# A change to a kernel

A Trainium2 kernel in raw Bass. Each change is traced through the code before it is run; then its result is given, and at the end why.

## The inputs

From the reference program:

~~~python
D_MODEL = 1024
BATCH = 1
SEQ = 512
DEPTH = 1
HEAD_DIM = 64
N_HEADS_SB = 8
N_HEADS_FOX = 8
D_SB = N_HEADS_SB * HEAD_DIM
D_FOX = N_HEADS_FOX * HEAD_DIM
D_FF = 2816
CONV_WIDTH = 3
Q_BLOCK = 128
LN_EPS = 1e-5
DEEPNORM_ALPHA = (2.0 * DEPTH) ** 0.25
DEEPNORM_BETA = (8.0 * DEPTH) ** -0.25
FORGET_BIAS_MEAN = 3.0
SPLIT_SIZES = (D_SB, D_SB, D_SB, D_FOX, D_FOX, D_FOX, N_HEADS_FOX, D_MODEL, D_MODEL)
SPLIT_POINTS = tuple(int(v) for v in np.cumsum(SPLIT_SIZES)[:-1])
N_IN = int(sum(SPLIT_SIZES))
kernel_name = 'hybrid_stickbreak_fox_convglu_deepnorm'
_drawn_inputs = setup_inputs
def setup_inputs(seed: int = 0) -> dict:
    key = jax.random.key(seed)
    ks = jax.random.split(key, 16)
    f32 = jnp.float32
    x = jax.random.normal(ks[0], (BATCH, SEQ, D_MODEL), f32)
    col_scale = np.ones((N_IN,), np.float32)
    bounds = (0,) + SPLIT_POINTS + (N_IN,)
    for idx in (2, 5):
        col_scale[bounds[idx]:bounds[idx + 1]] = DEEPNORM_BETA
    bias_offset = np.zeros((N_IN,), np.float32)
    bias_offset[bounds[6]:bounds[7]] = FORGET_BIAS_MEAN
    w_in = jax.random.normal(ks[1], (DEPTH, D_MODEL, N_IN), f32) * D_MODEL ** -0.5 * jnp.asarray(col_scale)
    b_in = 0.02 * jax.random.normal(ks[2], (DEPTH, N_IN), f32) + jnp.asarray(bias_offset)
    w_proj_sb = jax.random.normal(ks[3], (DEPTH, D_SB, D_MODEL), f32) * D_SB ** -0.5 * DEEPNORM_BETA
    w_proj_fox = jax.random.normal(ks[4], (DEPTH, D_FOX, D_MODEL), f32) * D_FOX ** -0.5 * DEEPNORM_BETA
    w_out = jax.random.normal(ks[5], (DEPTH, D_MODEL, D_MODEL), f32) * D_MODEL ** -0.5 * DEEPNORM_BETA
    ln1_g = 1.0 + 0.02 * jax.random.normal(ks[6], (DEPTH, D_MODEL), f32)
    ln1_b = 0.02 * jax.random.normal(ks[7], (DEPTH, D_MODEL), f32)
    w_up = jax.random.normal(ks[8], (DEPTH, D_MODEL, 2 * D_FF), f32) * D_MODEL ** -0.5
    w_conv = jax.random.normal(ks[9], (DEPTH, CONV_WIDTH, D_FF), f32) * CONV_WIDTH ** -0.5
    b_conv = 0.02 * jax.random.normal(ks[10], (DEPTH, D_FF), f32)
    w_down = jax.random.normal(ks[11], (DEPTH, D_FF, D_MODEL), f32) * D_FF ** -0.5 * DEEPNORM_BETA
    ln2_g = 1.0 + 0.02 * jax.random.normal(ks[12], (DEPTH, D_MODEL), f32)
    ln2_b = 0.02 * jax.random.normal(ks[13], (DEPTH, D_MODEL), f32)
    return {'x': x, 'w_in': w_in, 'b_in': b_in, 'w_proj_sb': w_proj_sb,
            'w_proj_fox': w_proj_fox, 'w_out': w_out, 'ln1_g': ln1_g, 'ln1_b': ln1_b,
            'w_up': w_up, 'w_conv': w_conv, 'b_conv': b_conv, 'w_down': w_down,
            'ln2_g': ln2_g, 'ln2_b': ln2_b}
def setup_inputs(seed=0):
    import zlib
    import numpy as np
    out = dict(_drawn_inputs(seed))
    spreads = {}
    factors = {'ln1_b': 2.741, 'b_conv': 8.0, 'ln2_g': 2.892, 'ln2_b': 2.747}
    for name, (base, spread) in spreads.items():
        noise = np.random.default_rng([zlib.crc32(name.encode()), seed]).standard_normal(out[name].shape)
        drawn = base * np.exp(spread * noise) if base else spread * noise
        out[name] = __import__('jax').numpy.asarray(drawn.astype(out[name].dtype))
    for name, factor in factors.items():
        out[name] = (out[name] * factor).astype(out[name].dtype)
    return out
~~~

## The kernel

This version passes the check below. Parts that the changes do not touch are left out, as marked.

~~~python
import concourse.bass as bass
from concourse import mybir
from contextlib import ExitStack
P = 128
D_MODEL = 1024
SEQ = 512
HEAD_DIM = 64
D_SB = 512
D_FOX = 512
N_FORGET = 8
D_FF = 2816
CONV_WIDTH = 3
LN_EPS = 1e-5
ALPHA = 2.0 ** 0.25
KB = D_MODEL // P
SB = SEQ // P
FB = D_FF // P
# ... lines 18 to 24 left out
def fills_of_halves():
    fills, gate = [], 0
# ... lines 27 to 37 left out
FILLS = fills_of_halves()
# ... lines 39 to 49 left out
        last = fill_banks[-1][-1]
# ... lines 51 to 54 left out
FILL_BANKS, MIXED_BANKS = banks_of_halves()
QK_BLOCK = {(h // 2 + 1, index): FIRST[h] + k for h in range(HALVES) for k, (kind, index) in enumerate(FILLS[h])
            if kind == "qk"}
N_MERGE = FIRST[HALVES]
N_UP = N_MERGE + KB
N_DOWN = N_UP + 2 * FB
# ... lines 61 to 69 stand in the diff
COL_CW = COL_F + 1
COL_CB = COL_CW + CONV_WIDTH * FB
COL_SEL = COL_CB + FB
COL_MASK = COL_SEL + 6
N_COLS = COL_MASK + N_FORGET
# ... lines 75 to 78 left out
def layer(nc, xT, x_tok, w_stream, w_out, cols, rows, square, out):
    f32, f32r, bf16 = mybir.dt.float32, mybir.dt.float32r, mybir.dt.bfloat16
    ACT, ALU, AX = mybir.ActivationFunctionType, mybir.AluOpType, mybir.AxisListType
    ds = bass.ds
    K = 1024
    area_w = (nc.sbuf_base + 63) // 64 * 64
    area_x, area_o, area_g = area_w + 32 * K, area_w + 64 * K, area_w + 96 * K
    area_a, area_c = area_w + 128 * K, area_w + 198 * K
    assert area_c + 5952 + 4 * K <= nc.sbuf_usable_end
    def at(name, shape, dt, offset):
        return nc.alloc_sbuf_tensor_at(name, shape, dt, offset=offset)
    w_raw = at("w_raw", [P, W_SLOTS, 1024], f32, area_w)
    w_lo = at("w_lo", [P, W_SLOTS, 1024], f32r, area_w)
    w_hi = at("w_hi", [P, W_SLOTS, 1024], f32r, area_w + 16 * K)
# ... lines 93 to 143 left out
    wout_lo = at("wout_lo", [P, KB, D_MODEL], f32r, area_a + 32 * K)
    mg_t = at("mg_t", [P, 2, SEQ], f32, area_a + 64 * K)
    warm = at("warm", [P, SEQ], bf16, area_a)
    aT = at("aT", [P, FB, SEQ], f32, area_a)
    conv = at("conv", [P, 2, SEQ], f32, area_a + 44 * K)
    gelu = at("gelu", [P, 2, SEQ], f32, area_a + 48 * K)
    s_at = {m: area_x + 8 * K * (m - 1) for m in range(1, 5)}
# ... lines 151 to 160 stand in the diff
    ident = at("ident", [P, P], f32, area_c + 2048 + 576)
    ident_bf = at("ident_bf", [P, P], bf16, area_c + 2624 + 1536)
    mask_bf = at("mask_bf", [P, 2, P], bf16, area_c + 2624 + 1792)
    sb_mask = at("sb_mask", [P, 2, P], f32, area_c + 2624 + 512)
    fx_mask = at("fx_mask", [P, SEQ], f32, area_g + 26 * K)
    small = area_c + 2624 + 2816
# ... lines 167 to 179 left out
    def plain(ap):
        return ap.bitcast(f32)
    with ExitStack() as ctx:
        ps = ctx.enter_context(nc.psum_tensor("ps", [P, 8 * 512], f32))
# ... lines 184 to 186 left out
        def sem(name):
            return ctx.enter_context(nc.semaphore(name))
        raw_in = [sem(f"raw_in{i}") for i in range(W_SLOTS)]
# ... lines 190 to 198 left out
        hi_ready, lo_ready = sem("hi_ready"), sem("lo_ready")
        wout_hi_done, wout_split = sem("wout_hi_done"), sem("wout_split")
        block_done = sem("block_done")
# ... lines 202 to 230 left out
                                                                sem("ln_halved"), sem("ln_scale"))
        ln_gained, ln_done = sem("ln_gained"), sem("ln_done")
        x1_turned, x1_hi_done, x1_split = sem("x1_turned"), sem("x1_hi_done"), sem("x1_split")
        cv_biased, cv_one, cv_done, gelu_done = sem("cv_biased"), sem("cv_one"), sem("cv_done"), sem("gelu_done")
# ... lines 235 to 241 stand in the diff
        FREE_MERGE = 4
        FREE_ACT = 2
        block = ctx.enter_context(nc.Block())
        def rows_of(e):
            return slice(HEAD_DIM * e, HEAD_DIM * (e + 1))
# ... lines 247 to 251 left out
            r = rows_of(e)
            return (sb_q, sb_k, fx_q)[j][e][r, :] if j < 3 else k_bias_rows[r, e, :]
        def f_columns(tile, half_):
            return tile[:, N_F % 4, :].rearrange("p (k c) -> p k c", c=P)[:, :, HEAD_DIM * half_:HEAD_DIM * (half_ + 1)]
# ... lines 256 to 263 stand in the diff
            return f % W_SLOTS if f < FB - 1 else W_SLOTS
        @block.sync
        def _(sp):
            def load(n, slot):
                sp.dma_start(w_raw[:, slot, :], w_stream[ds(n, 1), :, :].rearrange("o p c -> p (o c)")
                             if not isinstance(n, int) else w_stream[n, :, :]).then_inc(raw_in[slot], 16)
            def load_x(k):
                sp.dma_start(xT_raw[:, k, :], xT[k, :, :]).then_inc(x_in[k], 16)
            sp.dma_start(xT_raw[:, 0, :], xT[0, :, :]).then_inc(x_in[0], 16)
            sp.dma_start(w_raw[:, 0, 0:512], w_stream[0, :, 0:512]).then_inc(first_in, 16)
            sp.dma_start(w_raw[:, 0, 512:1024], w_stream[0, :, 512:1024]).then_inc(raw_in[0], 16)
# ... lines 275 to 279 left out
            sp.dma_start(col[:], cols).then_inc(const_in, 16)
            sp.dma_start(ident[:], square[:, 0, :]).then_inc(const_in, 16)
            sp.dma_start(sq_raw[:], square).then_inc(const_in, 16)
            sp.dma_start(vb_row[:], rows[0, :].partition_broadcast(P)).then_inc(vb_in, 16)
            def load_row(r):
                sp.dma_start(ln_rows[:, r, :], rows[1 + r, :].partition_broadcast(P)).then_inc(row_in[r], 16)
            def load_when_free(n):
                sp.wait_ge(block_done, n - (W_SLOTS - 1))
                load(n, n % W_SLOTS)
            def stack(b):
                for e in range(2):
                    own, other = rows_of(e), other_rows(e)
                    q, k = (sb_q[e], sb_k[e]) if b == 0 else (fx_q[e], fx_k[e])
                    k_other = k_lo[own, :] if b == 0 else k_bias_rows[own, e, :]
                    sp.dma_start(plain(q[other, :]), plain(q[own, :])).then_inc(stack_in[b], 16)
                    sp.dma_start(plain(k[other, :]), plain(k_other)).then_inc(stack_in[b], 16)
            for n in range(W_SLOTS, N_PAIR + 3):
                load_when_free(n)
                if n == N_PAIR + 2:
                    sp.wait_ge(qk_split, 2)
                    stack(0)
            for h in range(HALVES):
                pair = (h + 1) // 2
                for k in range(len(FILLS[h])):
                    load_when_free(FIRST[h] + 3 + k)
                    if h == 0 and k == 0:
                        sp.wait_ge(qk_split, 4)
                        stack(1)
                    if h % 2 == 1 and h < TAIL and k >= 2:
                        sp.wait_ge(qk_split, pair * 4 + 2 * (k - 1))
                        stack(k - 2)
            load_when_free(N_MERGE + 3)
            sp.wait_ge(fx_mixed, HALVES)
            for k in range(KB):
                if k == 3:
                    sp.wait_ge(o_split[0], HALVES)
                    sp.wait_ge(o_split[1], HALVES)
                sp.dma_start(wout_raw[:, k, :], w_out[P * k:P * (k + 1), :]).then_inc(wout_in[k], 16)
                if k % 2 == 1:
                    load_when_free(N_MERGE + 4 + k // 2)
            for s in range(SB):
                load_when_free(N_UP + s)
                sp.wait_ge(merged, FREE_MERGE + 2 * s + 2)
                sp.dma_start(x1[:, s, :], x_tok[P * s:P * (s + 1), :]).then_inc(tok_in[s], 16)
# ... lines 324 to 333 stand in the diff
            for n in range(N_UP + 4 + 4 * n_loop, N_DOWN + 4):
                load_when_free(n)
            for r in range(2, 4):
                load_row(r)
            sp.wait_ge(block_done, N_DOWN)
            for k in range(RESIDENT):
                sp.dma_start(r_raw[:, k, :], w_stream[N_RESIDENT + k, :, :]).then_inc(last_in[k], 16)
            n_loop = (N_RESIDENT - N_DOWN - 4) // 4
            with sp.Fori(0, n_loop) as i:
                for j in range(4):
                    sp.wait_ge(block_done, 4 * i + (N_DOWN + 1 + j))
# ... lines 345 to 347 left out
            for s in range(SB):
                for half_ in range(2):
                    cs = slice(512 * half_, 512 * (half_ + 1))
                    sp.wait_ge(ln_done, 2 * (SB + s) + half_ + 1)
                    sp.dma_start(out[P * s:P * (s + 1), cs], x1[:, s, cs]).then_inc(stored, 16)
            sp.wait_ge(stored, 16 * 2 * SB)
        @block.gpsimd
        def _(pool):
            def low(n, slot):
                pool.wait_ge(hi_ready, n + 1)
                for half_ in range(2):
                    cs = slice(512 * half_, 512 * (half_ + 1))
                    lo = nc.gpsimd.tensor_tensor(w_lo[:, slot, cs], w_raw[:, slot, cs], plain(w_hi[:, slot, cs]),
                                                 ALU.subtract)
                lo.then_inc(lo_ready, 1)
            def v_low(pair):
                for b in range(2):
                    pool.wait_ge(v_hi_done, pair * 2 + (b + 1))
                    nc.gpsimd.tensor_tensor(v_parts[:, b, :, :, 1, :], v_of_pair(pair, b),
                                            plain(v_parts[:, b, :, :, 0, :]), ALU.subtract).then_inc(v_split, 1)
# ... lines 368 to 372 left out
            pool.wait_ge(hi_ready, N_F + 1)
            nc.gpsimd.tensor_tensor(f_columns(w_hi, 1), f_columns(w_raw, 1), plain(f_columns(w_hi, 0)),
                                    ALU.subtract).then_inc(lo_ready, 1)
# ... lines 376 to 385 left out
            with pool.Fori(0, 2) as i:
                for j in range(4):
                    d = 4 * i + j
                    low(4 * i + (N_MERGE + 2 + j), (N_MERGE + 2 + j) % 4)
                    pool.wait_ge(wout_hi_done, d + 1)
                    row_block = (slice(None), ds(d, 1))
                    nc.gpsimd.tensor_tensor(wout_lo[row_block].rearrange("p o c -> p (o c)"),
# ... lines 393 to 429 stand in the diff
                    low(4 * i + (first + j), (first + j) % 4)
            for n in range(first + 4 * n_loop, N_RESIDENT):
                low(n, n % 4)
            for k in range(RESIDENT):
                pool.wait_ge(hi_ready, N_RESIDENT + k + 1)
                nc.gpsimd.tensor_tensor(r_lo[:, k, :], r_raw[:, k, :], plain(r_hi[:, k, :]),
                                        ALU.subtract).then_inc(lo_ready, 1)
        @block.scalar
        def _(act):
# ... lines 439 to 442 left out
            def arrived(n, slot, turn):
                act.wait_ge(raw_in[slot], turn * 16 + 16)
            def high(n, slot, turn, used):
                arrived(n, slot, turn)
                if used is not None:
                    act.wait_ge(block_done, used)
                nc.scalar.activation(w_hi[:, slot, :], w_raw[:, slot, :], ACT.Copy).then_inc(hi_ready, 1)
            def high_in_order(n):
                high(n, n % 4, n // 4, n - 3 if n >= 4 else None)
            table(SET_LN_EXP)
            for k in range(KB):
                act.wait_ge(x_in[k], 16)
                nc.scalar.activation(xT_hi[:, k, :], xT_raw[:, k, :], ACT.Copy).then_inc(xhi_ready, 1)
# ... lines 456 to 459 left out
                nc.scalar.activation(w_hi[:, 0, 512:1024], w_raw[:, 0, 512:1024], ACT.Copy).then_inc(hi_ready, 1)
            arrived(N_F, N_F % 4, N_F // 4)
            act.wait_ge(block_done, N_F - 3)
            nc.scalar.activation(f_columns(w_hi, 0), f_columns(w_raw, 0), ACT.Copy).then_inc(hi_ready, 1)
            for n in range(N_F + 1, N_F + 4):
                high_in_order(n)
            act.wait_ge(block_done, N_F + 1)
            for e in range(2):
                nc.scalar.activation(f_swap[rows_of(e), :], ps[other_rows(e), 0:SEQ], ACT.Copy).then_inc(f_swapped, 1)
# ... lines 469 to 497 left out
            def read_fill(h, k):
                kind, index = FILLS[h][k]
# ... lines 500 to 510 left out
            def half(h):
# ... lines 512 to 554 left out
                for b, mixed in ((1, fx_mixed), (0, sb_mixed)):
                    place = 512 * MIXED_BANKS[h][b]
# ... lines 557 to 573 left out
            for d in range(KB):
                for b in range(2):
                    gate = g_all[:, d + KB * b, :]
                    nc.scalar.activation(gate, gate, ACT.Sigmoid).then_inc(gated, 1)
                high_in_order(N_MERGE + d + 3)
                act.wait_ge(wout_in[d], 16)
                nc.scalar.activation(wout_hi[:, d, :], wout_raw[:, d, :], ACT.Copy).then_inc(wout_hi_done, 1)
# ... lines 581 to 589 left out
            def x1_high(s):
                for half_ in range(2):
                    act.wait_ge(x1_turned, 2 * s + half_ + 1)
                    nc.scalar.activation(x1T_hi[:, 4 * half_:4 * half_ + 4, P * s:P * (s + 1)],
                                         bank(2 * s + half_).rearrange("p (k c) -> p k c", c=P),
                                         ACT.Copy).then_inc(x1_hi_done, 1)
# ... lines 596 to 601 left out
            def a_high(f, slot):
                act.wait_ge(act_ready, f + (FREE_ACT + 1))
                if not isinstance(f, int) or W_SLOTS <= f < FB - 1:
                    act.wait_ge(block_done, f + (N_DOWN - W_SLOTS + 1))
                nc.scalar.activation(a_hi[:, slot, :], aT[:, ds(f, 1), :].rearrange("p o c -> p (o c)"),
                                     ACT.Copy).then_inc(a_hi_done, 1)
            def gate_conv(f, j):
                act.wait_ge(act_ready, f + 1)
                nc.scalar.activation(conv[:, j, :], bank(2 * j), ACT.Identity,
                                     bias=col[:, ds(COL_CB + f, 1)],
                                     scale=col[:, ds(f * CONV_WIDTH + (COL_CW + CONV_WIDTH - 1), 1)]
                                     ).then_inc(cv_biased, 1)
            def gate_gelu(f, j):
                act.wait_ge(cv_done, f + 1)
                nc.scalar.activation(gelu[:, j, :], conv[:, j, :], ACT.Gelu).then_inc(gelu_done, 1)
            def plain_up(f):
                act.wait_ge(block_done, N_UP + 2 * f + 1)
                gate_conv(f, f % 2)
                gate_gelu(f, f % 2)
# ... lines 621 to 664 stand in the diff
            plain_up(0)
            x_sum_high(2)
            high_in_order(N_UP + 5)
            high_in_order(N_UP + 6)
            plain_up(1)
            x_sum_high(3)
            high_in_order(N_UP + 7)
            plain_up(2)
# ... lines 673 to 688 stand in the diff
            plain_up(FB - 2)
            high_in_order(N_DOWN + 1)
            high_in_order(N_DOWN + 2)
            plain_up(FB - 1)
            table(SET_LN_EXP)
# ... lines 694 to 696 left out
            n_loop = (N_RESIDENT - N_DOWN - 5) // 4
# ... lines 698 to 703 left out
            for k in range(RESIDENT):
                act.wait_ge(last_in[k], 16)
                nc.scalar.activation(r_hi[:, k, :], r_raw[:, k, :], ACT.Copy).then_inc(hi_ready, 1)
# ... lines 707 to 711 left out
        def _(dve):
# ... lines 713 to 716 left out
            nc.vector.tensor_copy(w_hi[:, 0, 0:512], w_raw[:, 0, 0:512]).then_inc(first_hi, 1)
# ... lines 718 to 768 left out
            def split_qk(j, m, read):
                dve.wait_ge(block_read, read)
                whole = qk_t[:, j % 2, :]
                halves = [(rows_of(e), e) for e in range(2)]
# ... lines 773 to 822 left out
            def half(h):
# ... lines 824 to 853 left out
                for b in (1, 0):
                    place = 512 * MIXED_BANKS[h][b]
# ... lines 856 to 887 left out
            def ln_add(s, k, half_, bank_):
                part = half_of(s, half_)
# ... lines 890 to 894 left out
            def ln_norm(s, k, gain):
# ... lines 896 to 898 left out
                nc.vector.tensor_scalar(ln_var[:], bn_mv[:, 1:2], LN_EPS, None, ALU.add).then_inc(ln_vared, 1)
                if s == 0:
                    dve.wait_ge(row_in[gain], 16)
                nc.vector.scalar_tensor_tensor(x1[:, s, :], x1[:, s, :], bn_mv[:, 0:1], ln_rows[:, gain, :],
                                               ALU.subtract, ALU.mult).then_inc(ln_gained, 1)
                dve.wait_ge(ln_vared, k + 1)
                dve.wait_ge(ln_rooted, k + 1)
                nc.vector.scalar_tensor_tensor(ln_nt[:], ln_r0[:], ln_r0[:], ln_var[:], ALU.mult,
                                               ALU.mult).then_inc(ln_newton, 1)
                dve.wait_ge(ln_newton, k + 1)
                nc.vector.tensor_scalar(ln_nt[:], ln_nt[:], -0.5, 1.5, ALU.mult, ALU.add).then_inc(ln_halved, 1)
                dve.wait_ge(ln_halved, k + 1)
                nc.vector.tensor_tensor(ln_r[:], ln_nt[:], ln_r0[:], ALU.mult).then_inc(ln_scale, 1)
# ... lines 912 to 915 left out
                for half_ in range(2):
                    part = half_of(s, half_)
                    nc.vector.scalar_tensor_tensor(part, part, ln_r[:],
                                                   ln_rows[:, gain + 1, 512 * half_:512 * (half_ + 1)],
                                                   ALU.mult, ALU.add).then_inc(ln_done, 1)
# ... lines 921 to 935 left out
            dve.sem_inc(act_ready, FREE_ACT)
            def taps(f, j):
                for t, (before, after) in ((1, (cv_biased, cv_one)), (2, (cv_one, cv_done))):
                    dve.wait_ge(before, f + 1)
                    nc.vector.scalar_tensor_tensor(
                        conv[:, j, t:SEQ], ps[:, 512 * 2 * j:512 * (2 * j + 1) - t],
                        col[:, ds(f * CONV_WIDTH + (COL_CW + CONV_WIDTH - 1 - t), 1)], conv[:, j, t:SEQ],
                        ALU.mult, ALU.add).then_inc(after, 1)
            def times_up(f, j, ready, count):
                dve.wait_ge(gelu_done, f + 1)
# ... lines 946 to 959 stand in the diff
            def blocks(ap):
                return ap.rearrange("p k (s c) -> p k s c", c=P)
            def turned(keys):
                banks = ps[:, 4 * 512:8 * 512].rearrange("p (s b k c) -> p b k s c", s=2, b=2, c=P)
                return banks[:, keys, :, :, :]
            def x_sum(m):
                hi = lambda keys, tokens=0: blocks(plain(x_quarter(x1T_hi, keys, tokens)))
# ... lines 967 to 975 left out
                    if done is s_summed:
                        dve.wait_ge(s_part, m)
                    nc.vector.tensor_tensor(whole, a, b, op).then_inc(done, 1)
            def x_sum_low(m):
# ... lines 980 to 1014 stand in the diff
                         a_hi[:, slot, :]).then_inc(a_split, 1)
            dve.wait_ge(x1_split, 2 * SB)
            x_sum(1)
            x_sum(2)
            taps(0, 0)
            x_sum_low(1)
            times_up(0, 0, block_done, N_UP + 2)
            x_sum(3)
            plain_up(1)
            x_sum(4)
            x_sum_low(2)
            taps(2, 0)
# ... lines 1027 to 1038 stand in the diff
            plain_up(FB - 1)
            n_loop = (FB - 3) // 4
            with dve.Fori(0, n_loop) as i:
                for j in range(4):
                    a_low(4 * i + (j + 2), (j + 2) % 4)
            for f in range(2 + 4 * n_loop, FB):
# ... lines 1045 to 1050 left out
        def _(pe):
# ... lines 1052 to 1057 left out
            def weight_ready(n):
                pe.wait_ge(lo_ready, n + 1)
            def column_block(n, slot, bank_, ks=range(KB)):
# ... lines 1061 to 1065 left out
                if KB - 1 in ks:
                    last.then_inc(block_done, 1)
# ... lines 1068 to 1113 left out
            def half(h):
# ... lines 1115 to 1172 left out
                for b, split, hi, lo, mixed in ((1, fx_w_split, fx_hi, fx_lo, fx_mixed),
                                                (0, sb_w_split, sb_hi, sb_lo, sb_mixed)):
                    place = 512 * MIXED_BANKS[h][b]
# ... lines 1176 to 1188 left out
            with pe.Fori(0, 2) as i:
                for j in range(4):
# ... lines 1191 to 1200 left out
                    last.then_inc(block_done, 1)
# ... lines 1202 to 1227 left out
            def up(n, slot, bank_, start, end):
                weight_ready(n)
                for k in range(KB):
                    w = (slice(None), slot, slice(P * k, P * (k + 1)))
                    last = split_product(bank(bank_)[:, start:end], w_hi[w], w_lo[w], x1T_hi[:, k, start:end],
                                         x1T_lo[:, k, start:end], k == 0 and start == 0, k == KB - 1)
                if end == SEQ:
                    last.then_inc(block_done, 1)
            most = SEQ // 2
            pe.wait_ge(x1_split, SB)
            up(N_UP, N_UP % 4, 0, 0, most)
            up(N_UP + 1, (N_UP + 1) % 4, 1, 0, most)
            turn(SB - 1)
            up(N_UP + 2, (N_UP + 2) % 4, 2, 0, most)
            pe.wait_ge(x1_split, 2 * SB)
# ... lines 1243 to 1254 stand in the diff
                        last = split_product(out_, w_high[:, c], w_low[:, c], x_high[:, k, :], x_low[:, k, :],
                                             start and k == 0, False)
# ... lines 1257 to 1294 stand in the diff
                return split_product(bank(DOWN_BANKS[s][half_]), a_hi[as_], a_lo[as_], w_part_hi[ws], w_part_lo[ws],
                                     isinstance(f, int) and f == 0, isinstance(f, int) and f == FB - 1)
            for tokens in ((0, 1), (2, 3)):
                for f in range(2):
                    pe.wait_ge(a_split, f + 1)
                    weight_ready(f + N_DOWN)
                    for s in tokens:
                        if s >= 2:
                            pe.wait_ge(act_ready, FREE_ACT + FB - 3 + s)
                        for half_ in range(2):
                            last = down(s, half_, f, f, w_hi, w_lo, (N_DOWN + f) % 4)
                    if s == SB - 1:
                        last.then_inc(block_done, 1)
            def down_block(f, place):
# ... lines 1309 to 1313 left out
                last.then_inc(block_done, 1)
            n_loop = (FB - RESIDENT - 2) // 4
# ... lines 1316 to 1332 left out
def kernel(x, w_in, b_in, w_proj_sb, w_proj_fox, w_out, ln1_g, ln1_b, w_up, w_conv, b_conv, w_down, ln2_g, ln2_b):
# ... lines 1334 to 1340 left out
    q_sb, k_sb, v_sb, q_fx, k_fx, v_fx, f0, g0 = (0, 512, 1024, 1536, 2048, 2560, 3072, 3072 + N_FORGET)
# ... lines 1342 to 1348 left out
    gate = lambda g: columns(w_in, g0 + P * g)
# ... lines 1350 to 1385 left out
~~~

## The check

Each version is built for the chip and then run in the instruction-level simulator with its race detector on. The run must end, and the outputs must be finite and agree with the reference within bounds. A version can fail by a data race, a semaphore race, a deadlock, NaN or inf, wrong values, a read of memory that it has not written, or a refusal by the build. The simulator fills memory that was never written with NaN and refuses most reads of bytes that still belong to an earlier tile.

## Change 1, to the kernel above

~~~diff
--- before.py
+++ after.py
@@ -61,9 +61,14 @@
 N_BLOCKS = N_DOWN + FB
 W_SLOTS = 4
 RESIDENT = 5
-S_FROM, S_END = 2, FB // 2 - 1
-N_S = S_END - S_FROM
+S_FIRST, S_LAST, ROUND = 5, 19, 4
+ROUNDS = (S_LAST - S_FIRST + 2) // ROUND
 SUMS = (1, 2, 4, 3)
+def by_seven(f):
+    return S_FIRST <= f <= S_LAST and (f - S_FIRST) % ROUND < ROUND - 1
+def sevens_ahead(f):
+    return sum(map(by_seven, range(f)))
+N_S = sevens_ahead(FB)
 COL_QK = 0
 COL_G = COL_QK + 4 * PAIRS
 COL_F = COL_G + NG
@@ -151,10 +156,11 @@
     s_raw = {m: at(f"s_raw{m}", [P, KB // 2, SEQ // 2], f32, s_at[m]) for m in s_at}
     s_lo = {m: at(f"s_lo{m}", [P, KB // 2, SEQ // 2], f32r, s_at[m]) for m in s_at}
     s_hi = {m: at(f"s_hi{m}", [P, KB // 2, SEQ // 2], f32r, s_at[m] + 4 * K) for m in s_at}
-    t_raw = {m: at(f"t_raw{m}", [P, 512], f32, area_a + (50 + 2 * m) * K) for m in range(1, 5)}
+    t_raw = {m: at(f"t_raw{m}", [P, 512], f32, area_g + (14 + 2 * m) * K) for m in range(1, 5)}
     t_lo = {m: at(f"t_lo{m}", [P, 512], f32r, area_a + (50 + 2 * m) * K) for m in range(1, 5)}
     t_hi = {m: at(f"t_hi{m}", [P, 512], f32r, area_a + (58 + 2 * m) * K) for m in range(1, 5)}
     b11_lo = at("b11_lo", [P, 512], f32r, area_a + 68 * K)
+    b21_lo = at("b21_lo", [P, 512], f32r, area_c)
     p_copy = at("p_copy", [P, 4, SEQ // 2], f32, area_c + 5952)
     f_lhs = at("f_lhs", [P, SEQ], f32, area_c)
     col = at("col", [P, N_COLS], f32, area_c + 2048)
@@ -235,7 +241,7 @@
         act_ready, a_hi_done, a_split = sem("act_ready"), sem("a_hi_done"), sem("a_split")
         s_part, s_summed, s_hi_done, s_split = sem("s_part"), sem("s_summed"), sem("s_hi_done"), sem("s_split")
         t_summed, t_hi_done, t_split = sem("t_summed"), sem("t_hi_done"), sem("t_split")
-        p_done, p_copied, b21_lo = sem("p_done"), sem("p_copied"), sem("b21_lo")
+        p_done, p_copied, b21_split = sem("p_done"), sem("p_copied"), sem("b21_split")
         up_right, up_left, gate_left, gate_done = sem("up_right"), sem("up_left"), sem("gate_left"), sem("gate_done")
         STACK = 4 * 16
         N_RESIDENT = N_BLOCKS - RESIDENT
@@ -256,8 +262,18 @@
         def v_of_pair(pair, b):
             return v_all[:, :, ds(pair * P + D_SB * b, P)].rearrange("p s (e d) -> p s e d", e=2)
         HALF = SEQ // 2
-        GATE_SLOT, UP_SLOT = (N_UP + 2) % 4, (N_UP + 3) % 4
-        C11, C21, C12, C22 = (ps[:, c:c + HALF] for c in (1024, 1024 + HALF, 3 * 512, 5 * 512))
+        def block_of(f0, i):
+            return 8 * i + (N_UP + 2 * f0)
+        def count_of(f0, i, each, k=0):
+            return 3 * each * i + (each * sevens_ahead(f0) + k)
+        def slot_of(f0, g):
+            return (N_UP + 2 * f0 + g) % 4
+        def turn_of(f0, i, g):
+            return 2 * i + (N_UP + 2 * f0 + g) // 4
+        def quarters_of(f0):
+            j = f0 % 2
+            starts = 1024 * j, 1024 * j + HALF, 1024 * j + 512, (4 + j) * 512
+            return (ps[:, c:c + HALF] for c in starts)
         def x_quarter(tile, keys, tokens):
             return tile[:, 4 * keys:4 * keys + 4, HALF * tokens:HALF * (tokens + 1)]
         def a_slot(f):
@@ -324,10 +340,7 @@
                 if s < 2:
                     load_row(s)
             n_loop = (N_DOWN + 3 - N_UP - 4) // 4
-            assert n_loop == S_END
-            for n in range(N_UP + 4, N_UP + 4 + 4 * S_FROM):
-                load_when_free(n)
-            with sp.Fori(S_FROM, S_END) as i:
+            with sp.Fori(0, n_loop) as i:
                 for j in range(4):
                     sp.wait_ge(block_done, 4 * i + (N_UP + 1 + j))
                     load(4 * i + (N_UP + 4 + j), (N_UP + j) % 4)
@@ -393,37 +406,42 @@
                                             wout_raw[row_block].rearrange("p o c -> p (o c)"),
                                             plain(wout_hi[row_block].rearrange("p o c -> p (o c)")),
                                             ALU.subtract).then_inc(wout_split, 1)
-            for n in range(N_UP + 2, N_UP + 4 * S_FROM + 2):
-                low(n, n % 4)
-            def sum_low(i, m):
-                pool.wait_ge(t_hi_done, 4 * i + (SUMS.index(m) + 1 - 4 * S_FROM))
-                if m in (1, 2):
-                    pool.wait_ge(t_summed, 4 * i + (m + 1))
+            def sum_low(f0, i, m):
+                pool.wait_ge(t_hi_done, count_of(f0, i, 4, m))
                 nc.gpsimd.tensor_tensor(t_lo[m][:], t_raw[m][:], plain(t_hi[m][:]),
                                         ALU.subtract).then_inc(t_split, 1)
-            def quarters_low(i):
-                pool.wait_ge(hi_ready, 4 * i + (N_UP + 3))
-                nc.gpsimd.tensor_tensor(b11_lo[:], w_raw[:, GATE_SLOT, 0:512],
-                                        plain(w_hi[:, GATE_SLOT, 0:512]), ALU.subtract).then_inc(lo_ready, 1)
-                pool.wait_ge(hi_ready, 4 * i + (N_UP + 4))
-                nc.gpsimd.tensor_tensor(w_hi[:, UP_SLOT, 0:512], w_raw[:, UP_SLOT, 512:1024],
-                                        plain(w_hi[:, UP_SLOT, 512:1024]), ALU.subtract).then_inc(lo_ready, 1)
-            def up_low(i, more):
-                sum_low(i, 1)
-                pool.wait_ge(t_summed, 4 * i + 3)
-                nc.gpsimd.tensor_tensor(w_lo[:, GATE_SLOT, 512:1024], w_raw[:, GATE_SLOT, 512:1024],
-                                        plain(w_hi[:, GATE_SLOT, 512:1024]), ALU.subtract).then_inc(b21_lo, 1)
-                for m in (2, 3, 4):
-                    sum_low(i, m)
-                for j in range(4, 6):
-                    low(4 * i + (N_UP + j), (N_UP + j) % 4)
-                if more:
-                    quarters_low(i + 1)
-            quarters_low(S_FROM)
-            with pool.Fori(S_FROM, S_END - 1) as i:
-                up_low(i, True)
-            up_low(S_END - 1, False)
-            first = N_UP + 4 * S_END + 2
+            def seven_low(g0, i):
+                gate, up = slot_of(g0, 0), slot_of(g0, 1)
+                pool.wait_ge(hi_ready, block_of(g0, i) + 1)
+                if by_seven(g0 - 1):
+                    pool.wait_ge(block_done, block_of(g0 - 1, i) + 1)
+                nc.gpsimd.tensor_tensor(b11_lo[:], w_raw[:, gate, 0:512], plain(w_hi[:, gate, 0:512]),
+                                        ALU.subtract).then_inc(lo_ready, 1)
+                pool.wait_ge(hi_ready, block_of(g0, i) + 2)
+                nc.gpsimd.tensor_tensor(w_hi[:, up, 0:512], w_raw[:, up, 512:1024], plain(w_hi[:, up, 512:1024]),
+                                        ALU.subtract).then_inc(lo_ready, 1)
+                sum_low(g0, i, 1)
+                nc.gpsimd.tensor_tensor(b21_lo[:], w_raw[:, gate, 512:1024], plain(w_hi[:, gate, 512:1024]),
+                                        ALU.subtract).then_inc(b21_split, 1)
+                sum_low(g0, i, 2)
+            def up_low(f0, i):
+                if by_seven(f0):
+                    sum_low(f0, i, 3)
+                    sum_low(f0, i, 4)
+                if by_seven(f0 + 1):
+                    seven_low(f0 + 1, i)
+                else:
+                    for g in range(2):
+                        low(block_of(f0 + 1, i) + g, slot_of(f0 + 1, g))
+            pool.sem_inc(t_split, 4)
+            for f in range(S_FIRST):
+                up_low(f, 0)
+            with pool.Fori(0, ROUNDS - 1) as i:
+                for f in range(S_FIRST, S_FIRST + ROUND):
+                    up_low(f, i)
+            for f in range(S_LAST - 2, S_LAST + 2):
+                up_low(f, 0)
+            first = N_UP + 2 * S_LAST + 6
             n_loop = (N_RESIDENT - first) // 4
             with pool.Fori(0, n_loop) as i:
                 for j in range(4):
@@ -621,44 +639,45 @@
             def x_sum_high(m):
                 act.wait_ge(s_summed, m)
                 nc.scalar.activation(s_hi[m][:], s_raw[m][:], ACT.Copy).then_inc(s_hi_done, 1)
-            def w_sum_high(i, m):
-                act.wait_ge(t_summed, 4 * i + (SUMS.index(m) + 1))
+            def w_sum_high(f0, i, m):
+                act.wait_ge(t_summed, count_of(f0, i, 4, SUMS.index(m) + 1))
+                act.wait_ge(p_done, count_of(f0, i, 5, (1, 3, 4, 5)[m - 1]))
                 nc.scalar.activation(t_hi[m][:], t_raw[m][:], ACT.Copy).then_inc(t_hi_done, 1)
-            def gate_high(i):
-                arrived(None, GATE_SLOT, i + (N_UP + 2) // 4)
-                act.wait_ge(block_done, 4 * i + (N_UP - 1))
-                nc.scalar.activation(w_hi[:, GATE_SLOT, :], w_raw[:, GATE_SLOT, :], ACT.Copy).then_inc(hi_ready, 1)
-            def up_quarter_high(i):
-                arrived(None, UP_SLOT, i + (N_UP + 3) // 4)
-                act.wait_ge(block_done, 4 * i + N_UP)
-                nc.scalar.activation(w_hi[:, UP_SLOT, 512:1024], w_raw[:, UP_SLOT, 512:1024],
-                                     ACT.Copy).then_inc(hi_ready, 1)
-            def next_high(i, j):
-                n = N_UP + j
-                high(None, n % 4, i + n // 4, 4 * i + (n - 3))
-            def copy(i, k, place):
-                act.wait_ge(p_done, 5 * i + (k + 1 - 5 * S_FROM))
+            def next_high(f0, i, g):
+                slot = slot_of(f0, g)
+                own = slice(512, 1024) if g == 1 and by_seven(f0) else slice(0, 1024)
+                arrived(None, slot, turn_of(f0, i, g))
+                act.wait_ge(block_done, block_of(f0, i) + (g - 3))
+                nc.scalar.activation(w_hi[:, slot, own], w_raw[:, slot, own], ACT.Copy).then_inc(hi_ready, 1)
+            def copy(f0, i, k, place):
+                act.wait_ge(p_done, count_of(f0, i, 5, 6 + k))
                 nc.scalar.activation(p_copy[:, k, :], place, ACT.Copy).then_inc(p_copied, 1)
-            def up_high(i, more):
-                for m in SUMS[1:]:
-                    w_sum_high(i, m)
-                act.wait_ge(block_done, 4 * i + (N_UP + 1))
-                gate_conv(2 * i, 0)
-                copy(i, 0, C12)
-                next_high(i, 4)
-                copy(i, 1, C22)
-                gate_gelu(2 * i, 0)
-                next_high(i, 5)
-                copy(i, 2, C22)
-                copy(i, 3, C22)
-                if more:
-                    gate_high(i + 1)
-                act.wait_ge(gate_done, i + (1 - S_FROM))
-                gate_conv(2 * i + 1, 1)
-                if more:
-                    up_quarter_high(i + 1)
-                    w_sum_high(i + 1, 1)
-                gate_gelu(2 * i + 1, 1)
+            def up_high(f0, i):
+                before, now, after = map(by_seven, (f0 - 1, f0, f0 + 1))
+                c11, c21, c12, c22 = quarters_of(f0)
+                last = 4 * i + (f0 - 1)
+                if now:
+                    w_sum_high(f0, i, 4)
+                if before:
+                    act.wait_ge(gate_done, count_of(f0 - 1, i, 1, 1))
+                else:
+                    act.wait_ge(block_done, block_of(f0 - 1, i) + 1)
+                gate_conv(last, (f0 - 1) % 2)
+                if now:
+                    copy(f0, i, 0, c12)
+                    copy(f0, i, 1, c22)
+                gate_gelu(last, (f0 - 1) % 2)
+                next_high(f0 + 1, i, 0)
+                if now:
+                    copy(f0, i, 2, c22)
+                next_high(f0 + 1, i, 1)
+                if after:
+                    w_sum_high(f0 + 1, i, 1)
+                    w_sum_high(f0 + 1, i, 2)
+                if now:
+                    copy(f0, i, 3, c22)
+                if after:
+                    w_sum_high(f0 + 1, i, 3)
             high_in_order(N_UP + 3)
             x_sum_high(1)
             high_in_order(N_UP + 4)
@@ -673,16 +692,13 @@
             x_sum_high(4)
             high_in_order(N_UP + 8)
             high_in_order(N_UP + 9)
-            plain_up(3)
-            gate_high(S_FROM)
-            up_quarter_high(S_FROM)
-            w_sum_high(S_FROM, 1)
-            with act.Fori(S_FROM, S_END - 1) as i:
-                up_high(i, True)
-            up_high(S_END - 1, False)
-            high_in_order(N_DOWN - 2)
-            high_in_order(N_DOWN - 1)
-            act.wait_ge(p_done, 5 * N_S)
+            up_high(S_FIRST - 1, 0)
+            with act.Fori(0, ROUNDS - 1) as i:
+                for f in range(S_FIRST, S_FIRST + ROUND):
+                    up_high(f, i)
+            for f in range(S_LAST - 2, S_LAST + 2):
+                up_high(f, 0)
+            act.wait_ge(p_done, 5 * N_S + 5)
             a_high(0, 0)
             a_high(1, 1)
             high_in_order(N_DOWN)
@@ -946,14 +962,15 @@
                 dve.wait_ge(ready, count)
                 nc.vector.tensor_tensor(aT[:, ds(f, 1), :].rearrange("p o c -> p (o c)"), bank(2 * j + 1),
                                         gelu[:, j, :], ALU.mult).then_inc(act_ready, 1)
-            def times_halves(f, count):
+            def times_halves(f, j, count):
                 dve.wait_ge(gelu_done, f + 1)
-                dve.wait_ge(up_left, count)
-                dve.wait_ge(up_right, count)
-                halves = ps[:, 3 * 512:7 * 512].rearrange("p (t c) -> p t c", t=2)[:, :, 0:HALF]
-                nc.vector.tensor_tensor(aT[:, ds(f, 1), :].rearrange("p o (t c) -> p (o t) c", t=2), halves,
-                                        gelu[:, 1, :].rearrange("p (t c) -> p t c", t=2),
-                                        ALU.mult).then_inc(act_ready, 1)
+                _, _, c12, c22 = quarters_of(j)
+                for t, ready, part in ((0, up_left, c12), (1, up_right, c22)):
+                    dve.wait_ge(ready, count)
+                    cs = slice(HALF * t, HALF * (t + 1))
+                    half_done = nc.vector.tensor_tensor(aT[:, ds(f, 1), cs].rearrange("p o c -> p (o c)"), part,
+                                                        gelu[:, j, cs], ALU.mult)
+                half_done.then_inc(act_ready, 1)
             def plain_up(f):
                 taps(f, f % 2)
                 times_up(f, f % 2, block_done, N_UP + 2 * f + 2)
@@ -980,35 +997,47 @@
                 dve.wait_ge(s_hi_done, m)
                 dve.wait_ge(s_summed, m)
                 split_lo(s_lo[m][:], s_raw[m][:], s_hi[m][:]).then_inc(s_split, 1)
-            def w_sum(i, m):
-                b11, b21 = (w_raw[:, GATE_SLOT, 512 * k:512 * (k + 1)] for k in range(2))
-                b12, b22 = (w_raw[:, UP_SLOT, 512 * k:512 * (k + 1)] for k in range(2))
+            def w_sum(f0, i, m):
+                gate, up = slot_of(f0, 0), slot_of(f0, 1)
+                b11, b21 = (w_raw[:, gate, 512 * k:512 * (k + 1)] for k in range(2))
+                b12, b22 = (w_raw[:, up, 512 * k:512 * (k + 1)] for k in range(2))
                 a, b = {1: (b12, b11), 2: (b22, t_raw[1][:]), 4: (b21, t_raw[2][:]), 3: (b22, b12)}[m]
                 if m == 1:
-                    for slot in (GATE_SLOT, UP_SLOT):
-                        dve.wait_ge(raw_in[slot], 16 * i + (16 * ((N_UP + 2 + (slot == UP_SLOT)) // 4) + 16))
+                    for g in range(2):
+                        dve.wait_ge(raw_in[slot_of(f0, g)], 16 * turn_of(f0, i, g) + 16)
                 else:
-                    dve.wait_ge(t_summed, 4 * i + SUMS.index(m))
+                    dve.wait_ge(t_summed, count_of(f0, i, 4, SUMS.index(m)))
+                dve.wait_ge(t_split, count_of(f0, i, 4, m))
                 nc.vector.tensor_tensor(t_raw[m][:], a, b, ALU.subtract).then_inc(t_summed, 1)
-            def up_products(i, more):
-                count = i + (1 - S_FROM)
-                for m in SUMS[1:]:
-                    w_sum(i, m)
-                taps(2 * i, 0)
-                times_up(2 * i, 0, block_done, 4 * i + (N_UP + 2))
-                dve.wait_ge(p_copied, 4 * i + (3 - 4 * S_FROM))
-                dve.wait_ge(block_done, 4 * i + (N_UP + 4))
-                nc.vector.tensor_tensor(C12, C12, p_copy[:, 2, :], ALU.add).then_inc(up_left, 1)
-                dve.wait_ge(p_copied, 4 * i + (4 - 4 * S_FROM))
-                nc.vector.tensor_tensor(C22, C22, p_copy[:, 0, :], ALU.add).then_inc(up_right, 1)
-                dve.wait_ge(p_done, 5 * i + (5 - 5 * S_FROM))
-                nc.vector.tensor_tensor(C11, C11, p_copy[:, 1, :], ALU.add).then_inc(gate_left, 1)
-                dve.wait_ge(gate_left, count)
-                nc.vector.tensor_tensor(C21, C21, p_copy[:, 3, :], ALU.add).then_inc(gate_done, 1)
-                if more:
-                    w_sum(i + 1, 1)
-                taps(2 * i + 1, 1)
-                times_halves(2 * i + 1, count)
+            def up_products(f0, i):
+                before, now, after = map(by_seven, (f0 - 1, f0, f0 + 1))
+                last, j = 4 * i + (f0 - 1), (f0 - 1) % 2
+                if before:
+                    c11, c21, _, _ = quarters_of(f0 - 1)
+                    dve.wait_ge(p_done, count_of(f0 - 1, i, 5, 10))
+                    nc.vector.tensor_tensor(c11, c11, p_copy[:, 1, :], ALU.add).then_inc(gate_left, 1)
+                    dve.wait_ge(gate_left, count_of(f0 - 1, i, 1, 1))
+                    nc.vector.tensor_tensor(c21, c21, p_copy[:, 3, :], ALU.add).then_inc(gate_done, 1)
+                taps(last, j)
+                if after:
+                    w_sum(f0 + 1, i, 1)
+                if before:
+                    times_halves(last, j, count_of(f0 - 1, i, 1, 1))
+                else:
+                    times_up(last, j, block_done, block_of(f0 - 1, i) + 2)
+                if after:
+                    w_sum(f0 + 1, i, 2)
+                    w_sum(f0 + 1, i, 4)
+                _, _, c12, c22 = quarters_of(f0)
+                if now:
+                    dve.wait_ge(p_copied, count_of(f0, i, 4, 3))
+                    dve.wait_ge(block_done, block_of(f0, i) + 2)
+                    nc.vector.tensor_tensor(c12, c12, p_copy[:, 2, :], ALU.add).then_inc(up_left, 1)
+                if after:
+                    w_sum(f0 + 1, i, 3)
+                if now:
+                    dve.wait_ge(p_copied, count_of(f0, i, 4, 4))
+                    nc.vector.tensor_tensor(c22, c22, p_copy[:, 0, :], ALU.add).then_inc(up_right, 1)
             def a_low(f, slot):
                 dve.wait_ge(a_hi_done, f + 1)
                 split_lo(a_lo[:, slot, :], aT[:, ds(f, 1), :].rearrange("p o c -> p (o c)"),
@@ -1027,12 +1056,12 @@
             x_sum_low(3)
             times_up(2, 0, block_done, N_UP + 6)
             x_sum_low(4)
-            plain_up(3)
-            dve.sem_inc(t_summed, 4 * S_FROM)
-            w_sum(S_FROM, 1)
-            with dve.Fori(S_FROM, S_END - 1) as i:
-                up_products(i, True)
-            up_products(S_END - 1, False)
+            up_products(S_FIRST - 1, 0)
+            with dve.Fori(0, ROUNDS - 1) as i:
+                for f in range(S_FIRST, S_FIRST + ROUND):
+                    up_products(f, i)
+            for f in range(S_LAST - 2, S_LAST + 2):
+                up_products(f, 0)
             a_low(0, 0)
             a_low(1, 1)
             plain_up(FB - 2)
@@ -1243,12 +1272,11 @@
             for n in range(N_UP, N_UP + 3):
                 up(n, n % 4, n - N_UP, most, SEQ)
             up(N_UP + 3, (N_UP + 3) % 4, 3, 0, SEQ)
-            def plain_up(f, j):
-                pe.wait_ge(act_ready, f + 1)
+            def plain_up(f0, i=0):
+                pe.wait_ge(act_ready, 4 * i + (f0 + 1))
                 for g in range(2):
-                    m = 2 * j + g
-                    up(2 * f + (N_UP + g), (N_UP + m) % 4, m, 0, SEQ)
-            def seven_products(i):
+                    up(block_of(f0, i) + g, slot_of(f0, g), 2 * (f0 % 2) + g, 0, SEQ)
+            def seven_products(f0, i):
                 def times(out_, w_high, w_low, x_high, x_low, start=False):
                     for k in range(KB // 2):
                         c = slice(P * k, P * (k + 1))
@@ -1257,38 +1285,45 @@
                     return last
                 def x_parts(keys, tokens):
                     return x_quarter(x1T_hi, keys, tokens), x_quarter(x1T_lo, keys, tokens)
-                def sum_ready(k):
-                    pe.wait_ge(t_split, 4 * i + (k - 4 * S_FROM))
+                def sum_ready(m):
+                    pe.wait_ge(t_split, count_of(f0, i, 4, m + 4))
                 def copied(k):
-                    pe.wait_ge(p_copied, 4 * i + (k - 4 * S_FROM))
-                pe.wait_ge(act_ready, 2 * i + 2)
+                    pe.wait_ge(p_copied, count_of(f0, i, 4, k))
+                c11, c21, c12, c22 = quarters_of(f0)
+                gate, up_ = slot_of(f0, 0), slot_of(f0, 1)
+                pe.wait_ge(act_ready, 4 * i + (f0 + 1))
                 pe.wait_ge(s_split, 4)
                 sum_ready(1)
-                times(C12, t_hi[1], t_lo[1], s_hi[1], s_lo[1], True).then_inc(p_done, 1)
-                weight_ready(4 * i + (N_UP + 2))
-                times(C22, w_hi[:, GATE_SLOT, 0:512], b11_lo, *x_parts(0, 0), True).then_inc(p_done, 1)
-                pe.wait_ge(b21_lo, i + (1 - S_FROM))
-                times(C11, w_hi[:, GATE_SLOT, 512:1024], w_lo[:, GATE_SLOT, 512:1024], *x_parts(1, 0),
-                      True).then_inc(block_done, 1)
+                times(c12, t_hi[1], t_lo[1], s_hi[1], s_lo[1], True).then_inc(p_done, 1)
+                weight_ready(block_of(f0, i))
+                times(c22, w_hi[:, gate, 0:512], b11_lo, *x_parts(0, 0), True).then_inc(p_done, 1)
+                pe.wait_ge(b21_split, count_of(f0, i, 1, 1))
+                pe.wait_ge(t_summed, count_of(f0, i, 4, 3))
+                times(c11, w_hi[:, gate, 512:1024], b21_lo, *x_parts(1, 0), True).then_inc(block_done, 1)
                 sum_ready(2)
                 copied(2)
-                times(C22, t_hi[2], t_lo[2], s_hi[2], s_lo[2]).then_inc(p_done, 1)
-                weight_ready(4 * i + (N_UP + 3))
-                pe.wait_ge(t_summed, 4 * i + 4)
-                times(C12, w_hi[:, UP_SLOT, 512:1024], w_hi[:, UP_SLOT, 0:512], s_hi[4], s_lo[4]
-                      ).then_inc(block_done, 1)
+                times(c22, t_hi[2], t_lo[2], s_hi[2], s_lo[2]).then_inc(p_done, 1)
+                weight_ready(block_of(f0, i) + 1)
+                pe.wait_ge(t_summed, count_of(f0, i, 4, 4))
+                times(c12, w_hi[:, up_, 512:1024], w_hi[:, up_, 0:512], s_hi[4], s_lo[4]).then_inc(block_done, 1)
                 sum_ready(3)
                 copied(3)
-                times(C22, t_hi[3], t_lo[3], s_hi[3], s_lo[3]).then_inc(p_done, 1)
+                times(c22, t_hi[3], t_lo[3], s_hi[3], s_lo[3]).then_inc(p_done, 1)
                 sum_ready(4)
-                times(C21, t_hi[4], t_lo[4], *x_parts(1, 1)).then_inc(p_done, 1)
-            for f in range(2, 2 * S_FROM):
-                plain_up(f, f % 2)
-            with pe.Fori(S_FROM, S_END) as i:
-                plain_up(2 * i, 0)
-                seven_products(i)
-            for f in range(FB - 2, FB):
-                plain_up(f, f % 2)
+                times(c21, t_hi[4], t_lo[4], *x_parts(1, 1)).then_inc(p_done, 1)
+            def next_up(f0, i=0):
+                if by_seven(f0):
+                    seven_products(f0, i)
+                else:
+                    plain_up(f0, i)
+            for f in range(2, S_FIRST):
+                plain_up(f)
+            pe.sem_inc(p_done, 5)
+            with pe.Fori(0, ROUNDS - 1) as i:
+                for f in range(S_FIRST, S_FIRST + ROUND):
+                    next_up(f, i)
+            for f in range(S_LAST - 2, FB):
+                next_up(f)
             def down(s, half_, f, slot_a, w_part_hi, w_part_lo, slot_w):
                 as_ = (slice(None), slot_a, slice(P * s, P * (s + 1)))
                 ws = (slice(None), slot_w, slice(512 * half_, 512 * (half_ + 1)))
~~~

### Trace

**Step 1. The hunks.**
- Constants: `by_seven`, `sevens_ahead`, and a new `N_S` replace `S_FROM, S_END`.
- Buffers: `t_raw` moves to `area_g + (14 + 2 * m) * K`, and `b21_lo` becomes a tile at `area_c`.
- Semaphores: the name `b21_lo` becomes `b21_split`.
- Helpers: `block_of`, `count_of`, `slot_of`, `turn_of`, `quarters_of` (three banks per parity).
- SP: the up loads become one loop, `Fori(0, n_loop)`.
- Pool: `sum_low`, `seven_low`, `up_low`, `sem_inc(t_split, 4)`.
- ScalarE: `w_sum_high`, `next_high`, `copy`, `up_high`, and a final wait `5 * N_S + 5`.
- VectorE: `times_halves`, `w_sum`, `up_products`.
- TensorE: `plain_up`, `seven_products`, `next_up`, `sem_inc(p_done, 5)`.

**Step 2. Index sets.** FB = 22. `by_seven` holds for 5,6,7, 9,10,11, 13,14,15, 17,18,19, so N_S = 12 and ROUNDS = 16 // 4 = 4. The loops run i = 0..2 with f = 5..8, covering 5..16, and the tail covers 17..20 (on TensorE 17..21). A round moves 8 blocks, which keeps slots and adds 2 turns, as `turn_of` says. A round also adds 3 sevens, as in `3 * each * i`. At i = 2, f0+1 = 9 gives 6 + 3 = 9 sevens ahead, which equals `sevens_ahead(17)`.

**Step 3. Block streams.** SP has n_loop = 43 // 4 = 10 and loads N_UP+4..N_UP+43, after which the old remainder starts at N_UP+44. ScalarE ends its printed highs at N_UP+9; `up_high(4)` makes N_UP+10 and 11, and `up_high(20)` makes N_UP+43 = N_DOWN-1. Pool ends the earlier loop at N_UP+1; `up_low(0)` makes N_UP+2 and 3, `up_low(4)` makes 10 and 11, `up_low(20)` makes 42 and 43, and `first` = N_UP+44 = N_DOWN. No block is skipped or doubled.

**Step 4. Do the sum counts name the right sums?** Let s be the sevens ahead.
- VectorE issues 1,2,4,3. `SUMS.index(m) + 1` gives 1,2,4,3 for m = 1,2,3,4, which agrees.
- ScalarE issues 1,2,3 in `up_high(f0-1)` and 4 in `up_high(f0)`, so `t_hi_done` at 4s+m is right.
- Pool splits 1,2 and then 3,4. With the start of 4, sum m raises `t_split` to 4s+4+m, which `sum_ready` awaits.
- The last `p_done` is 5 + 60 = 65, matching `5 * N_S + 5`.

**Step 5. Can a sum tile be overwritten early?**
- `t_raw[m]`: `dve.wait_ge(t_split, count_of(f0, i, 4, m))` asks for 4s+m, the previous seven's split of m. That split follows the ScalarE read.
- `t_raw[1]` is also read by sum 2 and `t_raw[2]` by sum 4; the next sum in order waits on `t_summed` for each of these.
- `t_hi[m]`: the waits 5s+1, 3, 4, 5 are the previous seven's products of t1, t2, t3, t4, since p_done went 6,8,9,10 from its own base.
- `t_lo[m]` follows `t_hi_done`, hence the same product.

For f0 = 5 the two initial increments meet these waits. Each comes from the engine that makes all later increments and precedes them, so no other increment can stand in.

**Step 6. `b11_lo` and `b21_lo`.** For g0 = 6, Pool waits on `block_done` for block_of(5)+1, the third product of f = 5. TensorE matmuls complete in program order, so both low tiles have been read. For g0 = 9, `hi_ready` comes from `next_high(9, i, 0)`, which waited on block_of(9)-3 = block_of(7)+1: the same event for f = 7. The next seven cannot overwrite early.

`b21_lo` is 2048 bytes at `area_c`, ending where `col` starts, and it aliases `f_lhs`. The last use of `f_lhs` is in left-out lines.

**Step 7. `t_raw` in `area_g`.** It takes 16K..24K of that area, clear of `fx_mask`'s start at 26K. Whatever else lives there (probably gates and LN rows) is declared in left-out lines. `dve.wait_ge(x1_split, 2 * SB)` precedes every sum, so first-layer norm work has finished.

**Step 8. Weight slots.** Sum 1 waits on `raw_in` for both slots. The c11 product waits on `t_summed` 4s+3, after the reads of b11 and b21. The final c12 product waits on 4s+4, after b12 and b22. These products raise `block_done`, the only release for SP. Pool's reads are released through `lo_ready` and `b21_split`, both awaited. In the up slot only 512:1024 receives high parts, and Pool fills 0:512 before raising `lo_ready`.

**Step 9. PSUM.** Odd f uses banks 2,3,5; even f uses 0,1,4.
- copy 0 and copy 1 precede `copied(2)`, and copy 2 precedes `copied(3)`, so each reader of c12 or c22 is finished before TensorE returns to that bank.
- While copy 3 reads c22, TensorE writes c21 in bank 2j.
- The c12 add waits on block+2 and p_copied 4s+3; the c22 add waits on 4s+4; the c11 add waits on p_done 5s+10.
- Reuse at f0+2 waits on `act_ready` f0+3, which with FREE_ACT = 2 is the multiply of f0.

c21 has no start flag. The Trainium skill's PSUM page says a first matmul clears the bits of its whole bank; c11 starts that bank and writes only the other 256 columns, so c21's first matmul overwrites. Bank 4 is new, and `pe.wait_ge(s_split, 4)` comes after the x sums. Each add and multiply has one PSUM input.

**Step 10. `p_copy`.** Could copy 0 of f0 overwrite before the c22 add of f0-1 reads? `up_high(f0)` first waits on `gate_done` of f0-1, raised by a later VectorE instruction. The skill's PSUM page calls that queue strict FIFO, and the passing `low` already lets a second instruction's increment vouch for its first. For f0 = 9, `up_high(8)` waited on `gate_done` of f = 7. The two-part `times_halves` uses the same single increment.

**Step 11. Can the longer chain lock?** Take f0 = 6.
- TensorE needs sums 1 and 2, made in `up_low(5)`. Those need the f = 6 highs, which ScalarE issues after copies 0..2 of f = 5; those copies need only products fed by `up_low(4)`.
- Product t3 of f = 5 needs Pool's first work in `up_low(5)`, which needs `w_sum_high(5, i, 4)`, the first act of `up_high(5)`.
- Sum 3 of f = 6 on VectorE follows the c12 add of f = 5, needing copy 2; ScalarE awaits that sum only after copy 3.
- `gate_done` of f = 5 needs its last product, which needs nothing from `up_products(6)`.

At the start, `sem_inc(p_done, 5)` follows plain f = 4, whose weights were highed before `up_high(4)`. At the end, `up_high(20)` and `up_products(20)` finish f = 19, and the old calls take 20 and 21. No cycle appears.

**Step 12. Gate reuse.** `gate_conv(last)` waits on `act_ready` last+1, the multiply of last-2, so `conv` and `gelu` halves are free. The down products wait on `a_split`, after `up_products(20)`, so banks 4 and 5 are read out.

**Step 13. Weighing.** No fault was found. The riskiest new access is the early write of `t_raw[m]` for the next seven while the current one runs; it is closed by `dve.wait_ge(t_split, count_of(f0, i, 4, m))`. What remains is the unseen layout of `area_g` and `area_c`. The forecast is a pass.

Verdict before the run: it passes the check (chance of passing: 86 in 100).

### Result

The version passed the check.

## Why change 1 passed

A near version read memory that it had not written, or went out of bounds:

~~~text
RuntimeError: Attempt to read data for sbuf tensor w_lo_50 (id: 7) accessed memory that's potentially conflicting with
  - w_raw_49 (line 94, 
~~~

From that version to this one:

~~~diff
--- before.py
+++ after.py
@@ -440,6 +440,6 @@
                 for f in range(S_FIRST, S_FIRST + ROUND):
                     up_low(f, i)
-            for f in range(S_FIRST, S_FIRST + ROUND):
-                up_low(f, ROUNDS - 1)
+            for f in range(S_LAST - 2, S_LAST + 2):
+                up_low(f, 0)
             first = N_UP + 2 * S_LAST + 6
             n_loop = (N_RESIDENT - first) // 4
@@ -697,6 +697,6 @@
                 for f in range(S_FIRST, S_FIRST + ROUND):
                     up_high(f, i)
-            for f in range(S_FIRST, S_FIRST + ROUND):
-                up_high(f, ROUNDS - 1)
+            for f in range(S_LAST - 2, S_LAST + 2):
+                up_high(f, 0)
             act.wait_ge(p_done, 5 * N_S + 5)
             a_high(0, 0)
@@ -1061,6 +1061,6 @@
                 for f in range(S_FIRST, S_FIRST + ROUND):
                     up_products(f, i)
-            for f in range(S_FIRST, S_FIRST + ROUND):
-                up_products(f, ROUNDS - 1)
+            for f in range(S_LAST - 2, S_LAST + 2):
+                up_products(f, 0)
             a_low(0, 0)
             a_low(1, 1)
@@ -1312,18 +1312,17 @@
                 sum_ready(4)
                 times(c21, t_hi[4], t_lo[4], *x_parts(1, 1)).then_inc(p_done, 1)
-            def round_(i):
-                for f in range(S_FIRST, S_FIRST + ROUND):
-                    if by_seven(f):
-                        seven_products(f, i)
-                    else:
-                        plain_up(f, i)
+            def next_up(f0, i=0):
+                if by_seven(f0):
+                    seven_products(f0, i)
+                else:
+                    plain_up(f0, i)
             for f in range(2, S_FIRST):
                 plain_up(f)
             pe.sem_inc(p_done, 5)
             with pe.Fori(0, ROUNDS - 1) as i:
-                round_(i)
-            round_(ROUNDS - 1)
-            for f in range(S_FIRST + ROUND * ROUNDS, FB):
-                plain_up(f)
+                for f in range(S_FIRST, S_FIRST + ROUND):
+                    next_up(f, i)
+            for f in range(S_LAST - 2, FB):
+                next_up(f)
             def down(s, half_, f, slot_a, w_part_hi, w_part_lo, slot_w):
                 as_ = (slice(None), slot_a, slice(P * s, P * (s + 1)))
~~~

The easiest place to break is the hand-over from the last seven-product block, f = 19, to plain blocks f = 20 and 21. `by_seven` is decided while Python unrolls, from the literal f0, not from `4 * i + f0`. Inside the `Fori` loops, f0 = 8 correctly sees `by_seven(9)` true, since it stands for 8, 12, 16, followed by 9, 13, 17.

The near version ran its tail as f = 5..8 with `ROUNDS - 1` = 3. There f0 = 8 stands for 20, and `by_seven(9)` is still true although 21 is plain. Pool ran `seven_low(9, 3)`, which writes `b11_lo`, `b21_lo`, two `t_lo` tiles and half of the up slot in `w_hi`, but no `w_lo`. It still raised `lo_ready` twice, so `weight_ready` let `plain_up(21)` through. That matmul reads `w_lo`, whose bytes at `area_w` are also `w_raw`'s and still held the raw load. The message names `w_lo` conflicting with `w_raw`; that the reader is this matmul on the gate slot is likely, as no instruction is printed.

The passing version runs `for f in range(S_LAST - 2, S_LAST + 2)` with i = 0. At f0 = 20, `by_seven(21)` is false, so `up_low` takes the `low(...)` branch and writes `w_lo` for N_UP+42 and N_UP+43. The rule comes from the code and the message.

The trace in hindsight. The forecast was right. Step 3 decided it: "`up_low(20)` makes 42 and 43" by the plain branch. It never said that `by_seven` sees the literal f0, which is what the near version broke.

Step 11 is false where it says t3 "needs Pool's first work in `up_low(5)`, which needs `w_sum_high(5, i, 4)`". That first work is `sum_low(5, i, 3)`, which waits for `t_hi_done` 4s+3, met by `w_sum_high(5, i, 3)` at the end of `up_high(4)`. Of Pool's `sum_low(5, i, 3)` and `sum_low(5, i, 4)`, only the second waits for `w_sum_high(5, i, 4)`. Step 11 is also inexact on the f = 6 highs: `next_high(f0 + 1, i, 0)` comes before copy 2, and only the up high follows copies 0..2; the conclusion stands.

Steps 6 and 7 rested on left-out lines for `f_lhs` and `area_g`; the pass settles those for the simulator. Step 10 rested on queue order and a passing precedent; the chip was not run.

To carry over. When a round loop picks its code path in Python from a literal index plus a runtime round number, evaluate every predicate, including those on f0 - 1 and f0 + 1, at the true index in the last round. Check that the engine preparing an operand and the engine reading it choose the same path there, because matching semaphore counts do not show it.
